# A change to a kernel

A Trainium2 kernel in raw Bass. Each change is traced through the code before it is run; then its result is given, and at the end why.

## The inputs

From the reference program:

~~~python
D_MODEL = 1024
BATCH = 1
SEQ = 256
DEPTH = 2
GRID_W = 64
CTX_LEN = 256
N_MIXERS = 4
EPS = 1e-6
ROPE_THETA = 10000.0
Q_BLOCK = 128
FNET_GROUPS = 8
FNET_GROUP_DIM = D_MODEL // FNET_GROUPS
DIFF_HEAD_DIM = 64
DIFF_HEADS = D_MODEL // (2 * DIFF_HEAD_DIM)
HGRN_EXPAND = 128
HGRN_HEADS = D_MODEL // HGRN_EXPAND
HGRN_HEAD_V = D_MODEL // HGRN_HEADS
HGRN_FORGET_DIM = HGRN_HEADS * HGRN_EXPAND
HGRN_CHUNK = 64
GQA_HEAD_DIM = 128
GQA_Q_HEADS = D_MODEL // GQA_HEAD_DIM
GQA_KV_HEADS = 2
GQA_GROUP = GQA_Q_HEADS // GQA_KV_HEADS
D_FF = -(-8 * D_MODEL // (3 * 256)) * 256
N_FNET_LAYERS = len(range(0, DEPTH, N_MIXERS))
N_DIFF_LAYERS = len(range(1, DEPTH, N_MIXERS))
N_HGRN_LAYERS = len(range(2, DEPTH, N_MIXERS))
N_GQA_LAYERS = len(range(3, DEPTH, N_MIXERS))
DEPTH_2 = 1
N_META = 16
MLA_HEADS = 8
MLA_NOPE = 128
MLA_ROPE = 64
MLA_V = 128
MLA_Q_RANK = 256
MLA_KV_RANK = 256
MLA_WIDTH = MLA_HEADS * MLA_V
ROPE_BASE = 10000.0
NA_HEADS = 16
NA_HEAD_DIM = 64
def setup_inputs(seed=0):
    out = dict(first_inputs(seed))
    for name, value in second_inputs(seed + 1).items():
        if name != "x":
            out[name + "_2"] = value
    return out
def setup_inputs(seed=0):
    import zlib
    import numpy as np
    out = dict(_drawn_inputs(seed))
    spreads = {}
    factors = {'fnet_b_out': 7.473,
     'diff_q_gain': 8.0,
     'diff_k_gain': 8.0,
     'diff_lambda': 2.975,
     'diff_subln_gain': 5.308,
     'norm_w_2': 5.962,
     'q_lat_norm_w_2': 8.0,
     'kv_lat_norm_w_2': 8.0,
     'mla_qn_w_2': 8.0,
     'mla_qpe_w_2': 8.0,
     'mla_kn_w_2': 8.0,
     'mla_kpe_w_2': 8.0,
     'na_q_norm_w_2': 8.0,
     'na_k_norm_w_2': 8.0,
     'na_meta_bias_2': 3.872}
    for name, (base, spread) in spreads.items():
        noise = np.random.default_rng([zlib.crc32(name.encode()), seed]).standard_normal(out[name].shape)
        drawn = base * np.exp(spread * noise) if base else spread * noise
        out[name] = jnp.asarray(drawn.astype(out[name].dtype))
    for name, factor in factors.items():
        out[name] = (out[name] * factor).astype(out[name].dtype)
    return out
~~~

## The kernel

This version passes the check below. Parts that the changes do not touch are left out, as marked.

~~~python
import math
from contextlib import ExitStack
import numpy as np
import concourse.bass as bass
from concourse import mybir
F32 = mybir.dt.float32
F32R = mybir.dt.float32r
ACT = mybir.ActivationFunctionType
ALU = mybir.AluOpType
AX_X = mybir.AxisListType.X
P = 128
D = 1024
KD = D // P
L = 256
LC = 256
# ... lines 16 to 24 left out
N_META = 16
L2 = L + N_META
MLA_HEADS, MLA_NOPE, MLA_ROPE, MLA_V, MLA_RANK = 8, 128, 64, 128, 256
NA_HEADS, NA_DIM, NA_WIN_R, NA_WIN_C = 16, 64, 8, 16
# ... lines 29 to 45 left out
KEYS_W = 2 * NEAR + 2 * N_META
# ... lines 47 to 101 left out
    at, out = 0, {}
# ... lines 103 to 121 left out
for _g, _group in enumerate(ADA_GROUPS):
    _group.update(first=len(ADA_SLABS), pairs_before=sum(x["n"] for x in ADA_GROUPS[:_g]))
    for _i, _slot in enumerate(_group["slots"]):
# ... lines 125 to 127 left out
N_ADA_SLABS = len(ADA_SLABS)
LATE_TURN, LATE_AT = 1, 48
LATE_BOTH, LATE_ONE = 4, 4
LATE_ONE_AT = LATE_AT + 4 * LATE_BOTH
# ... lines 132 to 137 stand in the diff
            return ctx.enter_context(nc.sbuf_tensor(name, shape, dt))
        def sem(name):
# ... lines 140 to 146 stand in the diff
        hl = sb("hl", [P, KD, HW], F32R)
        ah = sb("ah", [P, 2, HW], F32R)
        al = sb("al", [P, 2, HW], F32R)
        raw = sb("raw", [P, RAW_SLOTS, SLAB])
        wh = sb("wh", [P, SPLIT_SLOTS, HALF], F32R)
        wl = sb("wl", [P, SPLIT_SLOTS, HALF], F32R)
        big = nc.alloc_sbuf_tensor_at("big", [P, 13824], F32, offset=BIG_AT)
        tab = sb("tab", [P, KEPT])
        ex = nc.alloc_sbuf_tensor_at("ex", [P, 2, 2, 512], F32, offset=EX_AT)
        lat_high = nc.alloc_sbuf_tensor_at("lat_high", [P, 2, L2], F32R, offset=EX_AT)
        lat_low = nc.alloc_sbuf_tensor_at("lat_low", [P, 2, L2], F32R, offset=EX_AT + 4 * 2 * L2)
        ones_r = nc.alloc_sbuf_tensor_at("ones_r", [P, P], F32R, offset=EX_AT + 4 * 4 * L2)
# ... lines 159 to 179 left out
        nm = sb("nm", [P, 3, 2])
        sm = sb("sm", [P, 3, 2])
        rc = sb("rc", [P, 3, 2])
        ex3 = ex[:].rearrange("p a b c -> p (a b c)")[:, 0:6 * KEYS[1]].rearrange("p (s c n) -> p s c n", s=3, c=2)
        PAIR = L2 + N_META
        exm = ex[:].rearrange("p a b c -> p (a b c)")[:, 0:3 * 2 * PAIR].rearrange("p (s n) -> p s n", s=3)
# ... lines 186 to 188 left out
        T, at = {}, 0
# ... lines 190 to 192 left out
        def view(at, n, pattern=None, **kw):
            v = big[:, at:at + n]
            return v.rearrange(pattern, **kw) if pattern else v
# ... lines 196 to 210 left out
        def ada_slot(name):
# ... lines 212 to 215 left out
            else:
                at = {"x0": 0, "x1": SLAB, "ab0": AB_AT, "ab1": AB_AT + SLAB, "tables": TRIG_AT, "free": 11264}[name]
                v = view(at, SLAB)
# ... lines 219 to 221 left out
        dq = view(0, 2048, "p (h n) -> p h n", h=8)
        dk = view(2048, 4096, "p (h n) -> p h n", h=8)
        dv = view(6144, 4096, "p (t e) -> p t e", t=4)
        exd = view(10240, 3072, "p (s c n) -> p s c n", s=3, c=2)
        qn = view(0, 2048, "p (h n) -> p h n", h=8)
# ... lines 227 to 233 stand in the diff
        kpe_turned = ex[:].rearrange("p a b c -> p (a b c)")[:, 2 * HW:2 * HW + L2]
        nq = view(0, 2048, "p (h n) -> p h n", h=8)
        nkx = view(6400, 8 * KEYS_W, "p (h n) -> p h n", h=8)
        ng = view(4352, 2048, "p (h n) -> p h n", h=8)
        runs = view(RUNS_AT, NA_HEADS * RUN, "p (h n) -> p h n", h=NA_HEADS)
        bias = view(6400 + 8 * KEYS_W, 4 * KEYS_W, "p (s n) -> p s n", s=4)
        nv_real = view(11664, 2048, "p (t e) -> p t e", t=2)
        assert RUNS_AT + NA_HEADS * RUN <= 4352 and 6400 + 12 * KEYS_W <= 11664
        x_ctx_flat = x_ctx[:].rearrange("p k n -> p (k n)")
        x_tok = x_lat[:].rearrange("p k n -> p (k n)").rearrange("p (t e) -> p t e", t=2)
# ... lines 244 to 251 stand in the diff
            return x_ctx_flat[rows, 6 * L + at - 512:6 * L + at - 512 + n]
        def nv_of(t, at, n):
            if t < 2:
                return nv_real[:, t, at:at + n]
            return nv_side(slice(0, N_META), at, n)
# ... lines 257 to 328 left out
        s_ar = sem("act_rounded")
        s_as = sem("act_split")
        s_unit = sem("unit_done")
        s_usq = sem("unit_squared")
# ... lines 333 to 338 stand in the diff
        s_meta = sem("meta_values_summed")
        s_urdy = sem("unit_ready")
        s_sc = sem("scores_done")
        s_mx = sem("row_max")
        s_ex = sem("exp_done")
        s_w = sem("weights_ready")
        s_tr = sem("weights_turned")
        s_trc = sem("weights_copied")
        s_pv = sem("pv_done")
# ... lines 348 to 370 left out
        def positive(eng, s, value):
            if type(value) is int and value <= 0:
                return
            eng.wait_ge(s, value)
# ... lines 375 to 452 left out
        def early_split(dve, k):
# ... lines 454 to 458 left out
            nc.vector.scalar_tensor_tensor(out=hl[:, k, EARLY:HW - 2], in0=x_lat[:, k, :],
                                           scalar=gsc[:, 1, 1, k, 0:1], in1=hh[:, k, EARLY:HW - 2].bitcast(F32),
                                           op0=ALU.mult, op1=ALU.subtract).then_inc(s_rows2, 1)
# ... lines 462 to 471 left out
        def latent_split(dve, k):
            dve.wait_ge(s_early2, k + 1)
            nc.vector.scalar_tensor_tensor(out=hl[:, k, LATE_ROWS:HW], in0=x_lat[:, k, :], scalar=par_of("norm_w", k),
                                           in1=hh[:, k, LATE_ROWS:HW].bitcast(F32), op0=ALU.mult,
                                           op1=ALU.subtract).then_inc(s_rows3, 1)
# ... lines 477 to 487 left out
        BASE, SPLIT_BASE, at = {}, {}, 0
# ... lines 489 to 515 left out
        def norm_rstd(act, link, name):
# ... lines 517 to 523 left out
            nc.scalar.activation(rstd[:, 0, 0:n], rstd[:, 1, 0:n], ACT.Exp, scale=-0.5).then_inc(s_rstd, 1)
# ... lines 525 to 534 left out
        def meta_round(act):
            act.wait_ge(s_metan, 1)
            nc.scalar.activation(meta_rows(hh), x_meta[:, :, :], ACT.Copy).then_inc(s_metar, 1)
# ... lines 538 to 542 left out
        def norm_round(act, name, between=None):
            tiles, _, parts, hi, _ = NORMS[name]
            parts = [part for part in parts if part[0] is not meta_of]
            for k in range(tiles):
# ... lines 547 to 550 left out
                for src, off, w, _, shift in parts:
                    ins = nc.scalar.activation(hi[:, k, off:off + w], norm_place(src, k, at, w), ACT.Identity,
                                               bias=shift(k) if shift else 0.0)
# ... lines 554 to 635 left out
        for s in range(4):
            for h in (2 * s, 2 * s + 1):
                DIFF_UNITS.append(unit("head", 2 * DQ_G[s] + h % 2, KD, 0, P, L, 1,
                                       red="half", dim=64, gain="dq", rope=("cos_d", "sin_d", L), out=[],
                                       dst=dq[:, h, :]))
            for t in range(4):
                DIFF_UNITS.append(unit("token", 2 * DV_G[s] + 1, KD, 0, 256, P, 2 * (t == 3), tok=t * P,
                                       dst=dv[:, t, s * 256:(s + 1) * 256]))
        for m in range(2):
            LAT_UNITS.append(unit("latent", 2 * G["lat"] + m, KD, 0, P, L, 1, src=LATE_ROWS, rows=(hh, hl),
                                  dst=lat32[:, m, 0:L]))
        for m in range(2):
            LAT_UNITS.append(unit("copy", 2 * G["lat"] + 2 + m, KD, 0, P, L2, 1, dst=lat32[:, m, L:HW]))
        LAT_UNITS.append(unit("head", 2 * G["kpe"] + 1, KD, 0, P, L2, 2, red="half", dim=64,
                              gain="kpe", rope=("cos_m", "sin_m", L2), out=[],
                              dst=[(slice(0, 64), slice(0, L2), kp[0:64, :]),
# ... lines 652 to 655 left out
        def query_units(f):
            q = 2 * UQ_G[f // 2] + f % 2
            return [unit("head", q, 2, j * MLA_NOPE, P, L, 0, red="ones", dim=128, gain="qn", rope=None,
                         out=[seg(qn[:, 2 * f + j, :], 0, L)], src=0) for j in range(2)] + \
                   [unit("head", q, 2, 2 * MLA_NOPE, P, L, 1, red="half", dim=64, gain="qpe",
                         rope=("cos_m", "sin_m", L), out=[], dst=qp[:, f, :], src=0)]
        def key_value_units(h2):
            q = 2 * UKV_G[h2 // 2] + h2 % 2
            keys = [unit("head", q, 2, j * 256, P, L2, 0, red="ones", dim=128, gain="kn", rope=None,
                         out=[seg(kn[:, 2 * h2 + j, :], 0, L2)] if j == 0 else
# ... lines 666 to 673 stand in the diff
                         2 * (t == (1 if s < 3 else 2)), tok=t * P, dst=nv_of(t, s * 256, 256)) for t in range(3)]
        na_v = [na_value_units(s) for s in range(4)]
        MLA_UNITS.append(na_v[0][0])
        for s in range(4):
# ... lines 678 to 690 left out
        for m in range(8):
            NA_UNITS.append(unit("head", 2 * G["naq"] + m, KD, 0, P, L, 1, red="half",
                                 dim=64, gain="naq", rope=None, out=[seg(nq[:, m, :], 0, L)]))
        for m in range(8):
            NA_UNITS.append(unit("head", 2 * G["nak"] + m, KD, 0, P, L2, 1, red="half",
                                 dim=64, gain="nak", rope=None,
                                 out=[seg(nkx[:, m, NEAR:NEAR + N_META], L, L2), seg(nkx[:, m, 0:NEAR], 0, NEAR),
                                      seg(nkx[:, m, NEAR + 2 * N_META:], L - NEAR, L)]))
        for u, bank in zip(na_v[3], (6, 7, 6)):
            NA_UNITS.append(dict(u, bank=bank))
        for m in range(8):
# ... lines 702 to 708 stand in the diff
                n_unit += 1
                n_mid += not u["frees"]
                u["mid"] = n_mid
                if u["kind"] == "head":
                    u["h"] = n_head
                    n_head += 1
                    if phase in (DIFF_UNITS, MLA_UNITS, NA_UNITS):
                        u["low"] = n_low
                        n_low += 1
                    if u["rope"]:
                        u["r"] = n_rope
                        n_rope += 1
                elif u["kind"] == "meta":
                    u["v"] = n_meta
                    n_meta += 1
                elif u["kind"] == "latent":
                    u["latent"] = i_latent
                    i_latent += 1
# ... lines 727 to 732 stand in the diff
        for phase in PHASES:
            deep = phase in (DIFF_UNITS, MLA_UNITS, NA_UNITS)
            banks = (0, 1, 2, 5, 6, 7) if deep else (0, 1, 2)
            for i, u in enumerate(phase):
                u["bank"] = u.get("bank", banks[i % len(banks)])
                u["lag"] = 2 if deep else 1
                u["prev"] = last_in.get(u["bank"])
                last_in[u["bank"]] = u
        ROPED = [u for u in ALL_UNITS if u.get("rope")]
        def unit_out(u):
            bank = u["bank"]
            if u["kind"] == "token":
                return ps[0:u["w"], bank, 0:u["cols"]]
            return ps[0:u["cols"], bank, 0:u["w"]]
# ... lines 747 to 751 left out
        def unit_start(pe, u, first_of_half):
# ... lines 753 to 755 left out
            if v:
                if v["kind"] == "head":
                    pe.wait_ge(s_unrm, v["h"] + 1)
                elif v["kind"] == "meta":
# ... lines 760 to 765 stand in the diff
            mh, ml = u.get("rows", (ah, al) if "src" in u else (hh, hl))
            off = u.get("src", 0)
            q = u["q"]
            first, last = k == 0, k == u["k"] - 1
            o = unit_out(u) if u["kind"] != "meta" else None
            if u["kind"] == "meta":
                ins = nc.tensor.matmul(ps[32 * (k % 4):32 * (k % 4) + N_META, u["bank"], 0:256], x_meta[:, k, :],
                                       raw[:, q // 2 % RAW_SLOTS, k * 256:(k + 1) * 256], start=(k < 4), stop=(k >= 4))
            elif u["kind"] == "token":
                tok = slice(u["tok"], u["tok"] + u["w"])
                if u["col"] is None:
# ... lines 777 to 815 left out
        def unit_sum(pe, u):
# ... lines 817 to 827 left out
            else:
                pe.wait_ge(s_usq, h + 1)
                positive(pe, s_urs, h - 1)
                nc.tensor.matmul(o, T[u["red"]][0:m, 0:m], square_of(u), start=True, stop=True).then_inc(s_usum, 1)
# ... lines 832 to 838 left out
        def unit_inverse(act, link, u):
# ... lines 840 to 843 left out
            link(nc.scalar.activation(inverse, ps[0:m, 3 + u["h"] % 2, 0:w], ACT.Ln,
                                      bias=eps_c[0:m, 0:1], scale=1.0 / u["dim"]))
            nc.scalar.activation(inverse, inverse, ACT.Exp, scale=-0.5).then_inc(s_urs, 1)
# ... lines 847 to 855 left out
        def units_pe(pe, phase, h_base=None, before=0):
# ... lines 857 to 878 left out
        def units_act(act, link, phase, halves=True):
            lag = phase[0]["lag"]
            for i in range(len(phase) + lag):
                if i < len(phase):
# ... lines 883 to 887 left out
                    if u["kind"] not in ("head", "meta", "latent"):
# ... lines 889 to 894 left out
                        ins.then_inc(s_ucp, 1)
# ... lines 896 to 899 left out
        def squares_split(pool, phase):
            for u in phase:
                if "low" in u:
# ... lines 903 to 905 left out
                    nc.gpsimd.tensor_tensor(low, sq[:, h % 2, 0:w], high.bitcast(F32),
                                            ALU.subtract).then_inc(s_ulow, 1)
        def meta_summed(dve, link, u):
# ... lines 909 to 915 left out
            nc.vector.tensor_tensor(u["dst"], part[3], so_far[3], ALU.add).then_inc(s_meta, 1)
        def units_dve(dve, link, mark, phase, halves=True):
            lag = phase[0]["lag"]
            for i in range(len(phase) + lag):
# ... lines 920 to 936 left out
                if i >= lag and phase[i - lag].get("rope"):
# ... lines 938 to 941 left out
                    positive(dve, s_urdy, u["r"])
                    tile = nrm[0:m, u["h"] % 2, 0:w]
                    places = u["dst"] if type(u["dst"]) is list else [(slice(0, m), slice(0, w), u["dst"])]
                    turned = places[0][2] if len(places) == 1 else kpe_turned
                    for b in range(m // 32):
                        to, at = slice(32 * b, 32 * b + 32), slice(32 * (b ^ 1), 32 * (b ^ 1) + 32)
                        mark(nc.vector.tensor_tensor(turned[to], tile[at], T[sin][at, 0:w], ALU.mult))
                    link(nc.vector.tensor_tensor(t1[0:m, 0:w], tile, T[cos][0:m, 0:w], ALU.mult))
                    for r, n, place in places:
                        ins = nc.vector.tensor_tensor(place, t1[r, n], turned[r, n], ALU.add)
# ... lines 952 to 957 stand in the diff
            if done:
                dve.wait_ge(s_urdy, done[-1]["r"] + 1)
        def chunk_plan(keys):
            return [(a, min(P, keys - a)) for a in range(0, keys, P)]
        ATT = {
            "diff": dict(heads=8, maps=2, keys=NT, scale=DIFF_DIM ** -0.5, pair=1, deep=3, ex=exd),
            "mla": dict(heads=4, maps=2, keys=L2, scale=(MLA_NOPE + MLA_ROPE) ** -0.5, pair=1),
            "na": dict(heads=8, maps=2, keys=L2, scale=NA_DIM ** -0.5, pair=1),
# ... lines 966 to 986 left out
        def bank_free(pe, units, bank):
            for u in [u for u in units if u["bank"] == bank][-1:]:
                if u["kind"] == "head":
                    pe.wait_ge(s_unrm, u["h"] + 1)
                else:
                    pe.wait_ge(s_ucp, u["c"] + 1)
            for u in [u for u in units if u["kind"] == "head" and 3 + u["h"] % 2 == bank][-1:]:
                pe.wait_ge(s_unrm, u["h"] + 1)
        def att_pe(pe, a, tail, last_unit):
            for i in range(a["steps"] + 6):
                if i == 2:
                    last_unit()
                if i < a["steps"]:
                    h, t = divmod(i, 2)
                    if i >= 2:
                        pe.wait_ge(s_ex, a["m0"] + (i - 1) * a["maps"])
# ... lines 1003 to 1012 left out
                if i % 2 == 1 and 0 <= (i - 5) // 2 < a["heads"]:
                    h = (i - 5) // 2
                    f = h // a["pair"]
                    pe.wait_ge(s_trc, a["s0"] + 2 * h + 2)
                    if h == 0:
                        pe.wait_ge(s_ucp, 16)
# ... lines 1019 to 1026 left out
                    ins.then_inc(s_pv, 1)
                if a["name"] == "diff" and i % 2 == 0 and 0 <= (i - 6) // 2 < a["heads"]:
                    sub_sum(pe, a, (i - 6) // 2)
                if 2 <= i < a["steps"] + 2:
# ... lines 1031 to 1034 left out
                    if j0 == 1:
                        pe.wait_ge(s_ucp, 16)
# ... lines 1037 to 1040 left out
                    ins.then_inc(s_tr, 1)
# ... lines 1042 to 1047 left out
        def att_act(act, link, a, last_unit):
            diff = a["name"] == "diff"
            for i in range(a["steps"] + 10):
# ... lines 1051 to 1054 left out
                if i < a["steps"]:
                    for c in range(a["maps"]):
                        act.wait_ge(s_mx, a["s0"] + i + 1)
                        src = ps[:, score_bank(a, i, c), 0:a["keys"]]
                        r = i % a["deep"]
                        if i >= a["deep"]:
                            act.wait_ge(s_tr, a["s0"] + i - a["deep"] + 1)
                        nc.scalar.activation(a["ex"][:, r, c, 0:a["keys"]], src, ACT.Exp,
                                             bias=nm[:, r, c:c + 1],
                                             accum_out=sm[:, r, c:c + 1]).then_inc(s_ex, 1)
                if 2 <= i < a["steps"] + 2:
                    j0 = i - 2
                    h, t = divmod(j0, 2)
                    act.wait_ge(s_tr, a["s0"] + j0 + 1)
                    if h >= 2:
                        act.wait_ge(s_pv, a["h0"] + h - 1)
# ... lines 1071 to 1078 left out
                    ins.then_inc(s_trc, 1)
                if diff and i % 2 == 1 and 0 <= (i - 5) // 2 < a["heads"]:
                    h = (i - 5) // 2
                    act.wait_ge(s_pv, a["h0"] + h + 1)
# ... lines 1083 to 1101 left out
        def o_round(act, a, f):
            act.wait_ge(s_on, a["g0"] + f + 1)
            nc.scalar.activation(o_out(a, f, hh), o_scaled(a, f), ACT.Copy).then_inc(s_or, 1)
        def o_split(dve, a, f):
            dve.wait_ge(s_or, a["g0"] + f + 1 - (DIFF_HEADS - 1))
            nc.vector.tensor_tensor(o_out(a, f, hl), o_scaled(a, f), o_out(a, f, hh).bitcast(F32),
                                    ALU.subtract).then_inc(s_os, 1)
        def heads_split(pool, a):
            for f in range(a["groups"] - 1):
# ... lines 1111 to 1113 left out
                nc.gpsimd.tensor_tensor(o_out(a, f, hl), o_scaled(a, f), o_out(a, f, hh).bitcast(F32),
                                        ALU.subtract).then_inc(s_os, 1)
        def att_dve(dve, link, mark, a, last_unit):
            diff = a["name"] == "diff"
            n, deep, exp = a["keys"], a["deep"], a["ex"]
            def inverse(i):
                dve.wait_ge(s_ex, a["m0"] + (i + 1) * a["maps"])
# ... lines 1121 to 1133 left out
            for i in range(a["steps"] + 10):
# ... lines 1135 to 1140 left out
                if i < a["steps"]:
                    b = score_bank(a, i, 0)
                    nc.vector.tensor_reduce(nm[:, i % deep, 0:a["maps"]], ps[:, b:b + a["maps"], 0:n], AX_X,
                                            ALU.max, negate=True).then_inc(s_mx, 1)
# ... lines 1145 to 1159 left out
                else:
                    per = 2 * a["pair"]
                    f, rest = divmod(i - per - 3, per)
                    if rest == 0 and 0 <= f < a["groups"]:
                        dve.wait_ge(s_pv, a["h0"] + a["pair"] * (f + 1))
# ... lines 1165 to 1170 left out
        A_MLA = ATT["mla"]
        MLA_STEPS, MLA_S0, MLA_M0, MLA_G0, MLA_H0 = (A_MLA[x] for x in ("steps", "s0", "m0", "g0", "h0"))
        def mla_pe(pe, tail):
            for i in range(MLA_STEPS + 4):
                if i < MLA_STEPS:
                    f, t = divmod(i, 2)
                    q = slice(t * P, (t + 1) * P)
                    if i >= 2:
                        pe.wait_ge(s_ex, MLA_M0 + 2 * (i - 1))
                    for c in range(2):
                        nc.tensor.matmul(ps[:, (i % 2) * 2 + c, 0:L2], qn[:, 2 * f + c, q], kn[:, 2 * f + c, :],
                                         start=True, stop=False)
                    for c in range(2):
                        r = slice(64 * c, 64 * c + 64)
                        ins = nc.tensor.matmul(ps[:, (i % 2) * 2 + c, 0:L2], qp[r, f, q], kp[r, :],
                                               start=False, stop=True)
                    ins.then_inc(s_sc, 1)
                if 2 <= i < MLA_STEPS + 2:
# ... lines 1189 to 1200 stand in the diff
                    if f >= 1:
                        pe.wait_ge(s_on, MLA_G0 + f)
# ... lines 1203 to 1238 stand in the diff
            for r in range(3):
                link(nc.vector.memset(exm[:, r, L2:PAIR], 0.0))
            for i in range(MLA_STEPS + 6):
                if i < MLA_STEPS:
                    dve.wait_ge(s_sc, MLA_S0 + i + 1)
                    b = (i % 2) * 2
                    nc.vector.tensor_reduce(nm[:, i % 3, 0:2], ps[:, b:b + 2, 0:L2], AX_X, ALU.max,
                                            negate=True).then_inc(s_mx, 1)
                if 1 <= i <= MLA_STEPS:
                    j = i - 1
                    dve.wait_ge(s_ex, MLA_M0 + 2 * i)
                    dve.wait_ge(v_ch, mark(nc.vector.reciprocal(rc[:, j % 3, 0:2], sm[:, j % 3, 0:2])))
# ... lines 1251 to 1256 stand in the diff
                    positive(dve, s_os, MLA_G0 + f - 1)
                    nc.vector.tensor_tensor(o_scaled(A_MLA, f), ps[:, 6, :].rearrange("p (c n) -> p c n", c=2),
                                            mg[:, 2 * f:2 * f + 2, :], ALU.mult).then_inc(s_on, 1)
                if i % 2 == 1 and 0 <= (i - 7) // 2 < 4:
# ... lines 1261 to 1263 left out
        NA_HEAD_UNITS = [u for u in NA_UNITS if u["kind"] == "head"]
# ... lines 1265 to 1297 left out
        def na_pe(pe, tail):
            pe.wait_ge(s_gap, 1)
            for i in range(NA_STEPS + 4):
                if i == 2:
                    units_pe(pe, NA_UNITS[-1:])
                if i < NA_STEPS:
                    f, t = divmod(i, 2)
                    if i >= 2:
                        pe.wait_ge(s_mx, na_max_done(i - 2))
# ... lines 1307 to 1317 left out
                if 2 <= i < NA_STEPS + 2:
# ... lines 1319 to 1324 left out
                    if j0 == 1:
                        pe.wait_ge(s_ucp, NA_UNITS[-2]["c"] + 1)
                    if j0 >= 2:
                        pe.wait_ge(s_trc, NA_S0 + j0 - 1)
# ... lines 1329 to 1334 left out
                    ins.then_inc(s_tr, 1)
                for g, k in PART_AT.get(i, ())[i == 4:]:
                    latent_part(pe, g, k)
                if i % 2 == 0 and 0 <= (i - 4) // 2 < 8:
                    f = (i - 4) // 2
                    pe.wait_ge(s_trc, NA_S0 + 2 * f + 2)
# ... lines 1341 to 1345 left out
                    head = [slice((2 * f + c) * NA_DIM, (2 * f + c + 1) * NA_DIM) for c in range(2)]
# ... lines 1347 to 1354 left out
                    ins.then_inc(s_pv, 1)
                tail(i)
        def na_act(act, link):
            for i in range(NA_STEPS + 5):
                if i == 2:
                    units_act(act, link, NA_UNITS[-1:], False)
                if i < NA_STEPS:
                    n = KEYS[i % 2]
                    for c in range(2):
                        act.wait_ge(s_mx, na_max_done(i) - 1 + c)
                        nc.scalar.activation(ex3[:, i % 3, c, 0:n], ex3[:, i % 3, c, 0:n], ACT.Exp, scale=-1.0,
                                             bias=nm[:, i % 3, c:c + 1],
                                             accum_out=sm[:, i % 3, c:c + 1]).then_inc(s_ex, 1)
                if 2 <= i < NA_STEPS + 2:
# ... lines 1369 to 1371 left out
                    act.wait_ge(s_tr, NA_S0 + j0 + 1)
                    if f >= 1:
                        act.wait_ge(s_pv, NA_H0 + f)
# ... lines 1375 to 1378 left out
                    nc.scalar.activation(wTs[rows, :, q], ps[0:n, 4 + j0 % 2, 2 * P:4 * P]
                                         .rearrange("p (c n) -> p c n", c=2), ACT.Copy).then_inc(s_trc, 1)
# ... lines 1381 to 1384 left out
        def na_dve(dve, link, mark):
            nc.vector.memset(wTs[0:112, :, :], 0.0).then_inc(s_sides, 1)
            dve.wait_ge(s_gap, 2)
            for i in range(NA_STEPS + 6):
# ... lines 1389 to 1391 left out
                if i < NA_STEPS:
# ... lines 1393 to 1395 left out
                    if i >= 3:
                        dve.wait_ge(s_tr, NA_S0 + i - 2)
                    for c in range(2):
                        if t == 0:
                            dve.wait_ge(s_bias, 2 * f + c + 1)
                        nc.vector.tensor_tensor_reduce(
                            out=ex3[:, i % 3, c, 0:n], in0=ps[:, (i % 2) * 2 + c, 0:n],
                            in1=bias[:, (2 * f + c) % 4, off:off + n], scale=-1.0, scalar=3.0e38,
                            op0=ALU.add, op1=ALU.min, accum_out=nm[:, i % 3, c:c + 1]).then_inc(s_mx, 1)
                if 1 <= i <= NA_STEPS:
                    j = i - 1
                    n = KEYS[j % 2]
                    dve.wait_ge(s_ex, NA_M0 + 2 * (j + 1))
                    dve.wait_ge(v_ch, mark(nc.vector.reciprocal(rc[:, j % 3, 0:2], sm[:, j % 3, 0:2])))
# ... lines 1410 to 1414 left out
                if i % 2 == 1 and 0 <= (i - 5) // 2 < 8:
                    f = (i - 5) // 2
                    dve.wait_ge(s_pv, NA_H0 + f + 1)
# ... lines 1418 to 1561 left out
        def _(pool):
# ... lines 1563 to 1601 left out
            def side_values(at, n):
                pool.dma_start(nv_side(slice(32, 64), at, n), nv_real[96:P, 0, at:at + n]).then_inc(s_side, 16)
                pool.dma_start(nv_side(slice(64, 96), at, n), nv_real[0:32, 1, at:at + n]).then_inc(s_side, 16)
# ... lines 1605 to 1607 left out
            nc.gpsimd.tensor_copy(ones_r[:, :], T["ones"]).then_inc(s_ones_r, 1)
            squares_split(pool, MLA_UNITS)
            pool.wait_ge(s_ucp, na_v[2][1]["c"] + 1)
# ... lines 1611 to 1615 left out
            nc.gpsimd.memset(bias[:, :, NEAR + N_META:NEAR + 2 * N_META], MASKED).then_inc(s_gap, 1)
# ... lines 1617 to 1624 left out
            for h in range(NA_HEADS):
# ... lines 1626 to 1628 left out
                if h >= 4 and h % 2 == 0:
                    pool.wait_ge(s_mx, na_max_done(h - 3))
                if h == 8:
                    pool.wait_ge(s_ucp, NA_UNITS[-2]["c"] + 1)
# ... lines 1633 to 1645 left out
        def _(act):
            def link(ins):
                a_count[0] += 1
                ins.then_inc(a_ch, 1)
                act.wait_ge(a_ch, a_count[0])
# ... lines 1651 to 1684 left out
            for g in range(KD):
# ... lines 1686 to 1691 left out
                nc.scalar.activation(m[:, :, 0:P + 1:P],
                                     ps[:, b, 0:2 * P + 2].rearrange("p (s n) -> p s n", s=2)[:, :, 0:P + 1:P],
                                     ACT.Copy).then_inc(s_f2q, 1)
# ... lines 1695 to 1698 left out
                nc.scalar.activation(by_column(hh[:, g, 0:NT]), by_row(mixed[:, g % 2, :]), ACT.Copy).then_inc(s_f2a, 1)
            for m, q in enumerate(FNET_OUT_Q):
# ... lines 1701 to 1703 left out
                nc.scalar.activation(ex[:, m % 2, 0, :], ps[:, m % 4, :], ACT.Identity, scale=1.0,
                                     bias=par_of("fnet_b", m)).then_inc(s_opa, 1)
# ... lines 1706 to 1724 left out
            def ffn_out(layer, g0, n, norm):
# ... lines 1726 to 1736 left out
                nc.scalar.activation(hh[:, 0, 0:n], big[:, 21 * n:22 * n], ACT.Copy).then_inc(s_ar, 1)
# ... lines 1738 to 1803 left out
            act.wait_ge(s_ucp, LAT_UNITS[3]["c"] + 1)
# ... lines 1805 to 1828 left out
        def _(dve):
            def link(ins):
                v_count[0] += 1
                ins.then_inc(v_ch, 1)
                dve.wait_ge(v_ch, v_count[0])
# ... lines 1834 to 1894 left out
            def add_halves(part):
                c = slice(part * 512, (part + 1) * 512)
                for a in range(2):
                    dve.wait_ge(s_second, 2 * part + a + 1)
                    first, r = xin[:, 2 * a, c], tok_rstd[:, 2 * a:2 * a + 1]
                    nc.vector.scalar_tensor_tensor(out=half_gap[a][:, c], in0=first, scalar=r, in1=half_sum[a][:, c],
                                                   op0=ALU.mult, op1=ALU.subtract).then_inc(s_halves, 1)
# ... lines 1902 to 1938 left out
            def outer_low(g):
                dve.wait_ge(s_f2a, g + 1)
                dve.wait_ge(s_f2d, g + 1)
                nc.vector.tensor_tensor(by_column(hl[:, g, 0:NT]), by_row(mixed[:, g % 2, :]),
                                        by_column(hh[:, g, 0:NT].bitcast(F32)), ALU.subtract).then_inc(s_f2v, 1)
# ... lines 1944 to 1986 left out
            for m, q in enumerate(FNET_OUT_Q):
                dve.wait_ge(s_opa, m + 1)
                add_gated(ex[:, m % 2, 0, :], 0, 2, m, L, 0, x_lat, 0)
                add_gated(ex[:, m % 2, 0, :], 0, 2, m, LC, L, x_ctx, 1).then_inc(s_x, 1)
# ... lines 1991 to 2002 left out
            def act_split(layer, k, at, n, q0):
                dve.wait_ge(s_ar, k + (layer * KF + 1))
                nc.vector.tensor_tensor(al[:, at % 2, 0:n], big[:, bass.ds(k * n, n)],
                                        ah[:, at % 2, 0:n].bitcast(F32), ALU.subtract).then_inc(s_as, 1)
            def query_latent(k):
                if k in (0, 3):
                    u = LAT_UNITS[k // 3]
                    unit_done(dve, u)
                    nc.vector.tensor_tensor(u["dst"], unit_out(u), rstd[:, 0, 0:L], ALU.mult).then_inc(s_latq, 1)
                if k == 0:
                    meta_split(dve)
            def ffn_out(layer, g0, n, norm):
# ... lines 2015 to 2029 left out
                nc.vector.tensor_tensor(hl[:, 0, 0:n], big[:, 21 * n:22 * n], hh[:, 0, 0:n].bitcast(F32),
                                        ALU.subtract).then_inc(s_as, 1)
# ... lines 2032 to 2158 left out
            for c in range(2):
                ins = nc.vector.tensor_copy(x_tok[:, 1, c * 512:(c + 1) * 512], ps[:, 6 + c, :])
            ins.then_inc(s_xtv, 1)
            split_next(dve, KPE["q"] - 1)
# ... lines 2163 to 2169 stand in the diff
            units_dve(dve, link, mark, NA_GATE_UNITS)
            units_dve(dve, link, mark, NA_UNITS[:-1])
            na_dve(dve, link, mark)
            split_next(dve, OUT_Q + 4, 8)
            dve.wait_ge(s_part, 4)
            for b in range(4):
                if b == 0:
                    dve.wait_ge(s_top, 1)
                elif b == 2:
                    dve.wait_ge(s_third, 1)
                elif b == 3:
# ... lines 2181 to 2184 left out
        def _(pe):
# ... lines 2186 to 2191 left out
            nc.tensor.transpose(ps[:, 0, 0:N_ADA], rows[0:N_ADA, 0:P], T["ident"][0:N_ADA, 0:N_ADA])
            nc.tensor.transpose(ps[:, 0, N_ADA:N_ADA + N_PAR], rows[0:N_PAR, P:2 * P],
                                T["ident"][0:N_PAR, 0:N_PAR]).then_inc(s_turn, 1)
# ... lines 2195 to 2441 left out
            def diff_tail(i):
                for m in {steps + 1: (0, 1), steps + 3: (2,), steps + 4: (3,)}.get(i, ()):
                    pe.wait_ge(s_ex, ATT["diff"]["maps"] * steps)
# ... lines 2445 to 2495 left out
            for u in (KPE, GATE_UNITS[0]):
                unit_start(pe, u, True)
                for k in range(KD):
                    unit_tile(u, k)
                    if u is not KPE and k == 3:
# ... lines 2501 to 2505 left out
            pe.wait_ge(s_xta, 1)
            units_pe(pe, MLA_UNITS)
            pe.wait_ge(s_urdy, ROPED[-1]["r"] + 1)
# ... lines 2509 to 2514 stand in the diff
                    u = NA_GATE_UNITS[i - MLA_STEPS]
                    unit_start(pe, u, True)
                    for k in range(KD):
# ... lines 2518 to 2521 left out
            pe.wait_ge(s_ucp, NA_GATE_UNITS[-1]["c"] + 1)
# ... lines 2523 to 2542 left out
            def na_tail(i):
                if i > NA_STEPS:
                    if i == NA_STEPS + 1:
                        pe.wait_ge(s_mx, na_max_done(NA_STEPS - 1))
# ... lines 2547 to 2584 left out
~~~

## The check

Each version is built for the chip and then run in the instruction-level simulator with its race detector on. The run must end, and the outputs must be finite and agree with the reference within bounds. A version can fail by a data race, a semaphore race, a deadlock, NaN or inf, wrong values, a read of memory that it has not written, or a refusal by the build. The simulator fills memory that was never written with NaN and refuses most reads of bytes that still belong to an earlier tile. The race detector takes semaphore waits and drains, with what follows from them, as order. Queue order serves between TensorE's matmuls and transposes, except in the row-tile case below; on another engine it does not order a compute instruction's write after an earlier compute instruction's read, whatever the distance. It also counts as data races, when nothing orders them, two engines on one PSUM bank and 32-partition quadrant, reads included; two matmuls from different row tiles of one tiling mode into one bank and quadrant; and two Pool instructions in which different Q7 cores both read or both write the same 16 partitions, the cores being counted from each operand's start partition. A wait on an engine's compute instruction covers its earlier compute instructions. Most reads of SBUF or PSUM bytes last written under another tensor's name are refused, padding included.

## Change 1, to the kernel above

~~~diff
--- before.py
+++ after.py
@@ -132,6 +132,9 @@
 LATE_SUMS = (LATE_BOTH + LATE_ONE) // 2
 BIG_AT = 174048
 EX_AT = BIG_AT - 4 * 2048
+CTX_AT = EX_AT - 4 * 2048
+MV_AT = 6544
+MV_LOW_AT = 3072
 def build(nc, d, out):
     with ExitStack() as ctx:
         def sb(name, shape, dt=F32):
@@ -140,7 +143,10 @@
             return ctx.enter_context(nc.semaphore(name))
         ps = ctx.enter_context(nc.psum_tensor("ps", [P, 8, 512], F32))
         x_lat = sb("x_lat", [P, KD, L])
-        x_ctx = sb("x_ctx", [P, KD, LC])
+        x_ctx = nc.alloc_sbuf_tensor_at("x_ctx", [P, KD, LC], F32, offset=CTX_AT)
+        mv_high = nc.alloc_sbuf_tensor_at("mv_high", [P, 2, 1024], F32R, offset=BIG_AT + 4 * MV_AT)
+        mv_low = [nc.alloc_sbuf_tensor_at(f"mv_low{t}", [P, 1024], F32R, offset=at)
+                  for t, at in enumerate((BIG_AT + 4 * MV_LOW_AT, CTX_AT))]
         x_meta = sb("x_meta", [P, KD, N_META])
         HW = L2 + L
         hh = sb("hh", [P, KD, HW], F32R)
@@ -227,7 +233,7 @@
         qp = view(2048, 1024, "p (f n) -> p f n", f=4)
         kn = view(4096, 8 * L2, "p (h n) -> p h n", h=8)
         kp = view(6272, L2)
-        mv = view(6544, 3072, "p (t e) -> p t e", t=3)
+        mv_meta = view(MV_AT + 2048, 1024)
         mg = view(9616, 2048, "p (h n) -> p h n", h=8)
         lat32 = ex[:].rearrange("p a b c -> p (a b c)")[:, 0:2 * HW].rearrange("p (k n) -> p k n", k=2)
         kpe_inverse = ex[:].rearrange("p a b c -> p (a b c)")[:, 2 * HW + L2:2 * HW + 2 * L2]
@@ -244,8 +250,9 @@
         wT = x_ctx_flat.rearrange("p (s c n) -> p s c n", s=2, c=4)
         wTn = x_ctx_flat[:, 0:2 * L].rearrange("p (c n) -> p c n", c=2)
         wTs = x_ctx_flat[:, 2 * L:4 * L].rearrange("p (c n) -> p c n", c=2)
-        wT2 = x_ctx_flat[:, 0:4 * L].rearrange("p (c j n) -> p c j n", c=2, j=2)
-        wTm = x_ctx_flat[0:32 + N_META, 4 * L:5 * L]
+        wT_high, wT_low = [w[:].rearrange("p a n -> p (a n)")[:, 0:4 * L].rearrange("p (c j n) -> p c j n", c=2, j=2)
+                           for w in (ah, al)]
+        wTm = x_ctx_flat[:, 4 * L:5 * L]
         def nv_side(rows, at, n):
             if at < 512:
                 return tab[rows, ROTARY_AT + at:ROTARY_AT + at + n]
@@ -333,6 +340,8 @@
         s_usum = sem("unit_summed")
         s_ulow = sem("unit_squares_split")
         s_ones_r = sem("rounded_ones_ready")
+        s_vlow = sem("latent_values_split")
+        s_tlow = sem("turned_weights_split")
         s_urs = sem("unit_rstd")
         s_unrm = sem("unit_normed")
         s_ucp = sem("unit_copied")
@@ -666,8 +675,10 @@
                          [seg(kn[:, 2 * h2 + j, 0:N_META], L, L2), seg(kn[:, 2 * h2 + j, N_META:L2], 0, L)],
                          src=L) for j in range(2)]
             values = [unit("token", q, 2, None, 256, P if t < 2 else N_META, int(t == 2), tok=L + t * P, src=L,
-                           dst=mv[:, t, h2 * 256:(h2 + 1) * 256] if t < 2 else
-                           [mv[32 * c:32 * c + N_META, 2, (2 * h2 + c) * P:(2 * h2 + c + 1) * P] for c in range(2)]) for t in range(3)]
+                           low_dst=mv_low[t][:, h2 * 256:(h2 + 1) * 256] if t < 2 else None,
+                           dst=mv_high[:, t, h2 * 256:(h2 + 1) * 256] if t < 2 else
+                           [mv_meta[32 * c:32 * c + N_META, (2 * h2 + c) * P:(2 * h2 + c + 1) * P]
+                            for c in range(2)]) for t in range(3)]
             return keys + values
         def na_value_units(s):
             return [unit("token" if t < 2 else "meta", 2 * NAV_G[s] + 1, KD, 0, 256, P if t < 2 else N_META,
@@ -702,7 +713,7 @@
             NA_GATE_UNITS.append(unit("silu", 2 * G["gna"] + m, KD, 0, P, L, 1, dst=ng[:, m, :]))
         DIFF_UNITS[-2]["bank"], DIFF_UNITS[-1]["bank"] = 6, 5
         PHASES = [DIFF_UNITS, LAT_UNITS, GATE_UNITS, MLA_UNITS, NA_GATE_UNITS, NA_UNITS]
-        n_unit = n_head = n_rope = n_copy = n_mid = n_meta = n_low = i_latent = 0
+        n_unit = n_head = n_rope = n_copy = n_mid = n_meta = n_low = n_vlow = i_latent = 0
         for phase in PHASES:
             for u in phase:
                 u["u"] = n_unit
@@ -727,6 +738,9 @@
                 else:
                     u["c"] = n_copy
                     n_copy += 1
+                if u.get("low_dst") is not None:
+                    u["vlow"] = n_vlow
+                    n_vlow += 1
         ALL_UNITS = [u for phase in PHASES for u in phase]
         META_UNITS = [u for u in ALL_UNITS if u["kind"] == "meta"]
         last_in = {}
@@ -760,6 +774,8 @@
                     pe.wait_ge(s_meta, v["v"] + 1)
                 elif v["kind"] == "latent":
                     pe.wait_ge(s_latq, v["latent"] + 1)
+                elif "vlow" in v:
+                    pe.wait_ge(s_vlow, v["vlow"] + 1)
                 else:
                     pe.wait_ge(s_ucp, v["c"] + 1)
         def unit_tile(u, k):
@@ -952,6 +968,11 @@
                     ins.then_inc(s_urdy, 1)
                 if i < len(phase) and phase[i]["kind"] == "meta":
                     meta_summed(dve, link, phase[i])
+                if i < len(phase) and "vlow" in phase[i]:
+                    u = phase[i]
+                    dve.wait_ge(s_ucp, u["c"] + 1)
+                    nc.vector.tensor_tensor(u["low_dst"], unit_out(u), u["dst"].bitcast(F32),
+                                            ALU.subtract).then_inc(s_vlow, 1)
                 for q in halves_after(phase, i) if halves else ():
                     split_next(dve, q)
             done = [u for u in phase if u.get("rope")]
@@ -1189,12 +1210,15 @@
                     j0 = i - 2
                     pe.wait_ge(s_w, MLA_S0 + j0 + 1)
                     if j0 >= 2:
-                        pe.wait_ge(s_trc, MLA_S0 + j0 - 1)
+                        pe.wait_ge(s_tlow, j0 - 1)
                     for c in range(2):
                         for j in range(2):
                             at = c * (PAIR + N_META) + j * P
                             nc.tensor.transpose(ps[:, 4 + j0 % 2, (2 * c + j) * P:(2 * c + j + 1) * P],
                                                 exm[:, j0 % 3, at:at + P], T["ident"])
+                    positive(pe, s_trc, MLA_S0 + j0 if j0 else 0)
+                    nc.tensor.transpose(ps[0:32 + N_META, 7, 0:P],
+                                        exm[:, j0 % 3, L:L2 + 2 * N_META], T["ident"]).then_inc(s_tr, 1)
                 if i % 2 == 0 and 0 <= (i - 4) // 2 < 4:
                     f = (i - 4) // 2
                     pe.wait_ge(s_trc, MLA_S0 + 2 * f + 2)
@@ -1203,36 +1227,41 @@
                     for c in range(2):
                         o, head = ps[:, 6, c * L:(c + 1) * L], slice((2 * f + c) * P, (2 * f + c + 1) * P)
                         for j in range(2):
-                            nc.tensor.matmul(o, mv[:, j, head], wT2[:, c, j, :],
-                                             start=(j == 0), stop=False)
-                        ins = nc.tensor.matmul(o, mv[0:32 + N_META, 2, head], wTm, start=False, stop=True)
+                            nc.tensor.matmul(o, mv_high[:, j, head], wT_high[:, c, j, :], start=(j == 0), stop=False)
+                        for j in range(2):
+                            nc.tensor.matmul(o, mv_low[j][:, head], wT_high[:, c, j, :], start=False, stop=False)
+                        nc.tensor.matmul(o, mv_meta[:, head], wTm, start=False, stop=False)
+                        pe.wait_ge(s_tlow, 2 * f + 2)
+                        for j in range(2):
+                            ins = nc.tensor.matmul(o, mv_high[:, j, head], wT_low[:, c, j, :], start=False,
+                                                   stop=(j == 1))
                     ins.then_inc(s_pv, 1)
-                if 2 <= i < MLA_STEPS + 2:
-                    if j0 >= 1:
-                        pe.wait_ge(s_trc, MLA_S0 + j0)
-                    nc.tensor.transpose(ps[0:32 + N_META, 7, 0:P], exm[:, j0 % 3, L:L2 + 2 * N_META], T["ident"])\
-                        .then_inc(s_tr, 1)
                 tail(i)
         def mla_act(act):
+            def exps(i):
+                act.wait_ge(s_mx, MLA_S0 + i + 1)
+                if i >= 3:
+                    act.wait_ge(s_tr, MLA_S0 + i - 2)
+                for c in range(2):
+                    nc.scalar.activation(exm[:, i % 3, c * PAIR:c * PAIR + L2], ps[:, (i % 2) * 2 + c, 0:L2],
+                                         ACT.Exp, bias=nm[:, i % 3, c:c + 1],
+                                         accum_out=sm[:, i % 3, c:c + 1]).then_inc(s_ex, 1)
+            def turned_out(j0):
+                f, t = divmod(j0, 2)
+                act.wait_ge(s_tr, MLA_S0 + j0 + 1)
+                if f >= 1:
+                    act.wait_ge(s_pv, MLA_H0 + f)
+                nc.scalar.activation(wT_high[:, :, :, t * P:(t + 1) * P],
+                                     ps[:, 4 + j0 % 2, :].rearrange("p (c j n) -> p c j n", c=2, j=2), ACT.Copy)
+                nc.scalar.activation(wTm[0:32 + N_META, t * P:(t + 1) * P],
+                                     ps[0:32 + N_META, 7, 0:P], ACT.Copy).then_inc(s_trc, 1)
             for i in range(MLA_STEPS + 5):
-                if i < MLA_STEPS:
-                    act.wait_ge(s_mx, MLA_S0 + i + 1)
-                    if i >= 3:
-                        act.wait_ge(s_tr, MLA_S0 + i - 2)
-                    for c in range(2):
-                        nc.scalar.activation(exm[:, i % 3, c * PAIR:c * PAIR + L2], ps[:, (i % 2) * 2 + c, 0:L2],
-                                             ACT.Exp, bias=nm[:, i % 3, c:c + 1],
-                                             accum_out=sm[:, i % 3, c:c + 1]).then_inc(s_ex, 1)
+                if i < MLA_STEPS and i % 2 == 0:
+                    exps(i)
                 if 2 <= i < MLA_STEPS + 2:
-                    j0 = i - 2
-                    f, t = divmod(j0, 2)
-                    act.wait_ge(s_tr, MLA_S0 + j0 + 1)
-                    if f >= 1:
-                        act.wait_ge(s_pv, MLA_H0 + f)
-                    nc.scalar.activation(wT2[:, :, :, t * P:(t + 1) * P],
-                                         ps[:, 4 + j0 % 2, :].rearrange("p (c j n) -> p c j n", c=2, j=2), ACT.Copy)
-                    nc.scalar.activation(wTm[:, t * P:(t + 1) * P], ps[0:32 + N_META, 7, 0:P],
-                                         ACT.Copy).then_inc(s_trc, 1)
+                    turned_out(i - 2)
+                if i < MLA_STEPS and i % 2 == 1:
+                    exps(i)
                 if i % 2 == 0 and 0 <= (i - 6) // 2 < 4:
                     o_round(act, A_MLA, (i - 6) // 2)
         def mla_dve(dve, link, mark):
@@ -1251,6 +1280,13 @@
                     w = exm[:, j % 3, :].rearrange("p (c n) -> p c n", c=2)[:, :, 0:L2]
                     nc.vector.tensor_tensor(w, w, bass.AP(tensor=rc, offset=2 * (j % 3), ap=[[6, P], [1, 2], [0, L2]]),
                                             ALU.mult).then_inc(s_w, 1)
+                if 2 <= i < MLA_STEPS + 2:
+                    j0 = i - 2
+                    q = slice(j0 % 2 * P, (j0 % 2 + 1) * P)
+                    dve.wait_ge(s_trc, MLA_S0 + j0 + 1)
+                    nc.vector.tensor_tensor(wT_low[:, :, :, q],
+                                            ps[:, 4 + j0 % 2, :].rearrange("p (c j n) -> p c j n", c=2, j=2),
+                                            wT_high[:, :, :, q].bitcast(F32), ALU.subtract).then_inc(s_tlow, 1)
                 if i % 2 == 1 and 0 <= (i - 5) // 2 < 4:
                     f = (i - 5) // 2
                     dve.wait_ge(s_pv, MLA_H0 + f + 1)
@@ -2163,7 +2199,8 @@
             units_dve(dve, link, mark, LAT_UNITS[-1:], False)
             norm_dve(dve, "lat")
             split_next(dve, KPE["q"])
-            link(nc.vector.memset(mv[0:32 + N_META, 2, :], 0.0))
+            link(nc.vector.memset(mv_meta, 0.0))
+            link(nc.vector.memset(wTm, 0.0))
             units_dve(dve, link, mark, GATE_UNITS)
             units_dve(dve, link, mark, MLA_UNITS)
             mla_dve(dve, link, mark)
@@ -2509,6 +2546,7 @@
             pe.wait_ge(s_unrm, max(u["h"] for u in MLA_UNITS if u["kind"] == "head") + 1)
             pe.wait_ge(s_ucp, max(u["c"] for u in MLA_UNITS if "c" in u) + 1)
             pe.wait_ge(s_meta, 3)
+            pe.wait_ge(s_vlow, 8)
             def mla_tail(i):
                 if MLA_STEPS <= i < MLA_STEPS + 3:
                     pe.wait_ge(s_ex, MLA_M0 + 2 * MLA_STEPS)
~~~

### Trace

1. Hunks in order.
- `CTX_AT`, `MV_AT = 6544`, `MV_LOW_AT = 3072` are added.
- `x_ctx` moves to `CTX_AT`. New tensors: `mv_high` at big words 6544..8592, `mv_low0` at big words 3072..4096, `mv_low1` at `x_ctx` words 0..1024.
- `mv` becomes `mv_meta`, big words 8592..9616.
- `wT2` becomes `wT_high`/`wT_low` in `ah`/`al` words 0..1024. `wTm` grows to 128 partitions, `x_ctx` words 1024..1280.
- Semaphores `s_vlow` and `s_tlow` are added.
- Value units with t<2 write `mv_high` and get a `low_dst` and a `vlow` number.
- `unit_start` waits on `s_vlow` for such a predecessor.
- `units_dve` adds the low subtract from PSUM.
- `mla_pe`: banks 4/5 wait on `s_tlow`, the bank 7 transpose moves up, and the PV group becomes seven matmuls.
- `mla_act`: split into `exps` and `turned_out`, reordered for odd i.
- `mla_dve`: adds the `wT_low` subtract.
- Memsets of `mv_meta` and `wTm`; PE waits `s_vlow >= 8`.

2. Layout. `CTX_AT` = 174048 − 8192 − 8192 = 157664, and `x_ctx` is 8·256·4 = 8192 bytes, ending at `EX_AT`. It leaves the `sb` allocations at the same size, so the total does not grow; the allocator's high mark is not printed. `qp` ends at 3072 and `kn` starts at 4096, so `mv_low0` fills the gap. `kp` ends at 6272+272 = 6544, and `mv_meta` ends at 9616 where `mg` starts. `mv_low1` and `wTm` are adjacent and disjoint. `ah` holds 2·528 = 1056 words, enough for 1024.

3. `vlow` count and banks. Four `h2` values with two units each give 8 increments, matching `pe.wait_ge(s_vlow, 8)`. The subtract waits `s_ucp >= c+1`, so ScalarE has left the bank and written `mv_high`. PE reuses the bank only after `s_vlow >= vlow+1`. The last units in a bank are covered by the wait for 8. The subtract has one PSUM input and one SBUF input, which is legal on VectorE. Could it block DVE in a cycle? It waits on unit i's copy, which needs only earlier units; the halves schedule is left out.

4. `s_tlow` and `s_trc` in `mla_pe`. At j0=2 the wait is `s_tlow >= 1`, the subtract for j0=0, which itself waited `s_trc >= MLA_S0+1`. Bank 4 is therefore free of both readers. At j0=7 the wait is 6, the subtract for j0=5, same bank 5. The bank 7 transpose at j0 waits `s_trc >= MLA_S0+j0`, the copy of j0−1. At i=4 PE waits for `turned_out(1)`, which needs `s_tr` from PE step 3 and no `s_pv` since f=0. At i=5, j0=3, PE waits for `turned_out(2)`, which needs `s_tr` and `s_pv` from PE step 4, both issued earlier. No cycle forms there.

5. ACT order. ACT runs exps(0), exps(1), exps(2), out(0), out(1), exps(3), exps(4), out(2), out(3), exps(5). out(1) needs PE step 3, whose scores wait on exps(1) (`MLA_M0+4`) and whose transposes wait on `s_w` for j=1. DVE step 4 runs max(4), waits for exps(3), scales, then the subtract for j0=2, waiting on out(2). out(2) sits behind exps(4), which needs max(4), already issued, and `s_tr >= S0+2`. PE step 4 needs `s_w` for j=2 (DVE step 3) and `s_tlow >= 2` (DVE step 3, needing out(1)). Every wait is reachable.

6. Overwrites of the weights. `wT_high` half t for head pair f is written after `s_pv >= MLA_H0+f`, so the previous PV has read it. The earlier subtract's read of that half (j0−2) precedes `s_tlow >= j0−1`, which PE waits before the transposes that raise `s_tr`. `wT_low` is written after `s_trc`, which follows that same `s_pv` wait. `ah`/`al` were last read by the MLA unit matmuls on PE, ahead of `s_tr`. PV reads both halves after `s_trc >= S0+2f+2` and `s_tlow >= 2f+2`, all under the names `ah` and `al`. All 1024 words are written by then.

7. The PV group. `start=(j == 0)` is set once per c. For c=1 it clears the bits of bank 6, and the Trainium skill, "PSUM — Partial Sum Buffer", states that data stays; group c=0 is complete by then. The meta matmul now spans 128 rows. `mv_meta` and `wTm` rows 48..127 are zero from the memsets, and rows 0..47 of `wTm` are copied each step. The sum is unchanged apart from the dropped low×low term.

8. Memsets. Do they hit live bytes? `mv_meta` covers partitions 48..127 that the old memset left alone, in the old `dv` range of a finished phase. `wTm` lies in `x_ctx`, which served as `wT` for the diff attention and as the context stream of earlier layers. Besides `mv_low1`, the only printed use in this phase is `nv_side`, at words 1536 onward, which is disjoint. Both memsets go through `link` before the later DVE increments that PE waits on. Whether `x_ctx` holds anything during the latent phase is in lines left out.

9. Names after MLA, `x_ctx`. Words 0..1024 are last written as `mv_low1` on all partitions. NA then uses `wTn` (0..512) and `wTs` (512..1024) under `x_ctx`. `nc.vector.memset(wTs[0:112, :, :], 0.0)` rewrites partitions 0..111 only. The printed copy `wTs[rows, :, q]` writes rows among these. A PV read of `wTs` beyond what is rewritten would be refused as another tensor's bytes. The bound 112 = 96+16 fits a read of 112 rows; the reads themselves are left out. The memset follows DVE's wait `s_pv >= MLA_H0+4` at i=11, so PE's reads of `mv_low1` are complete.

10. Names after MLA, `big`. `mv_low0` covers 3072..4096, and `runs` ends at or below 4352, so it may overlap. `mv_high` covers 6544..8592, inside `nkx` (6400 + 8·`KEYS_W`). The key units write `nkx` columns `0:NEAR`, `NEAR:NEAR+N_META` and `NEAR+2*N_META:`. The gap `NEAR+N_META:NEAR+2*N_META` is not written by them. `na_pe` waits `s_gap >= 1` while `na_dve` waits 2, and the printed `bias` memset is one increment. The other increment, which PE needs before the scores, sits in lines left out near it and matches a fill of the key gap. If that fill comes after the `s_ucp` wait for `na_v[2][1]` but before `mv` was finished with, the old PV would have read damaged values, so the passing layout requires it after MLA. The load time of `runs` is not printed: a load before or during MLA would collide with the new `mv_low0` write. The old MLA layout left 3072..4096 unused, and `runs` below 4352 reaches into `kn` or `qp` unless it lies wholly inside that gap. `ng` starts at 4352, and `nq` ends at 2048, so `runs` likely starts at 2048, over `qp`, which forces a load after MLA.

11. The `runs` write against the new readers. A load ordered after the MLA scores only, the last readers of `qp` and `kn`, would not cover the PV reads of `mv_low0`, which come later. The wait on that load is left out, so no fault follows from the printed lines.

12. Weighing. All printed waits close, counts agree, and no printed read meets foreign or unwritten bytes. The riskiest new access is `mv_low0` in big words 3072..4096, whose own write and read are closed by `pe.wait_ge(s_vlow, 8)`, while its later reuse as `runs` is not printed. The forecast is a pass, with a data race there as the main alternative.

Verdict before the run: it passes the check (chance of passing: 57 in 100).

### Result

The version passed the check. It also gave the right result on a Trainium2 chip.

## Why change 1 passed

A near version failed with a data race:

~~~text
PsumBankConflict: PSUM bank conflict (core 0): PE WRITE(ps) and the earlier Activation READ(ps) both use PSUM bank 7, partitions 0-31, and nothing orders them: the earlier instruction is Activation instruction #772 and engine PE is only synchronized with Activation instructions through #768.
Prior Instruction I-2783 : ACT Activation out=[dt.float32@x_ctx_49_set+1024:[[2048, 48], [1, 128]]] in=[dt.float32@ps_set+3584:[[4096, 48], [1, 128]], 0, 1, 0] func=ActivationFunctionType.Copy  update:S[weights_copied]++1
[cut]
~~~

From that version to this one:

~~~diff
--- before.py
+++ after.py
@@ -1217,5 +1217,6 @@
                             nc.tensor.transpose(ps[:, 4 + j0 % 2, (2 * c + j) * P:(2 * c + j + 1) * P],
                                                 exm[:, j0 % 3, at:at + P], T["ident"])
-                    nc.tensor.transpose(ps[0:32 + N_META, 7, j0 % 2 * P:(j0 % 2 + 1) * P],
+                    positive(pe, s_trc, MLA_S0 + j0 if j0 else 0)
+                    nc.tensor.transpose(ps[0:32 + N_META, 7, 0:P],
                                         exm[:, j0 % 3, L:L2 + 2 * N_META], T["ident"]).then_inc(s_tr, 1)
                 if i % 2 == 0 and 0 <= (i - 4) // 2 < 4:
@@ -1254,5 +1255,5 @@
                                      ps[:, 4 + j0 % 2, :].rearrange("p (c j n) -> p c j n", c=2, j=2), ACT.Copy)
                 nc.scalar.activation(wTm[0:32 + N_META, t * P:(t + 1) * P],
-                                     ps[0:32 + N_META, 7, j0 % 2 * P:(j0 % 2 + 1) * P], ACT.Copy).then_inc(s_trc, 1)
+                                     ps[0:32 + N_META, 7, 0:P], ACT.Copy).then_inc(s_trc, 1)
             for i in range(MLA_STEPS + 5):
                 if i < MLA_STEPS and i % 2 == 0:
~~~

The tightest place is PSUM bank 7 in `mla_pe`. At every step j0, TensorE transposes into `ps[0:32 + N_META, 7, 0:P]`, and ScalarE reads it in the last copy of `turned_out`, which increments `s_trc`.

The change turns the wait on banks 4 and 5 into `pe.wait_ge(s_tlow, j0 - 1)`. That implies only `s_trc >= MLA_S0 + j0 - 1`, the copy of step j0−2. The copy of step j0−1 is covered by `positive(pe, s_trc, MLA_S0 + j0 if j0 else 0)`. The kernel above had the same protection as `pe.wait_ge(s_trc, MLA_S0 + j0)`, in the block the change removes.

The near version dropped this wait and alternated columns with `j0 % 2 * P:(j0 % 2 + 1) * P`. The message names the ScalarE copy into `x_ctx` at +1024 over 48 partitions (`wTm`), updating `weights_copied`, reading `ps_set+3584`, which is 7·512, column 0 of bank 7: an even step. The PE write is cut from the message; in the printed code it is the next odd step's transpose into columns 128..256, since the `s_tlow` wait already orders the transposes from two steps later on after this copy.

The rule comes from the message and agrees with the Trainium skill, "PSUM — Partial Sum Buffer": two engines on one bank and quadrant collide even on disjoint columns, so the guard goes by bank. The near version on a chip: not run.

The trace in hindsight. Step 4 decided it: it closed bank 7 with the wait `s_trc >= MLA_S0+j0`, the line the near version lacks.

Step 10's "`mv_high` covers 6544..8592, inside `nkx`" cannot be checked from the printed lines: `KEYS_W` rests on `NEAR`, which is not printed. Nothing printed shows it false.

Steps 3, 8, 9, 10 and 11 rested on left-out lines; step 10 guessed the start of `runs` and the fill of the key gap.

The passing run settles those doubts for the check: no race on `mv_low0` against `runs`, no refused read of bytes left under `mv_low1` or `mv_high`, and no live data under the `wTm` memset. The chip run gave the right result.

To carry over. When a TensorE write to PSUM is moved, or the wait ahead of it changes semaphore, compute which step's reader the new wait implies for each bank written. Alternating columns inside one bank and quadrant does not replace a wait on the previous reader.
